# A change to a kernel

A Trainium2 kernel in Tile for eight cores. Each change is traced through the code before it is run; then its result is given, and at the end why.

## The inputs

From the reference program:

~~~python
D_MODEL = 1024
BATCH = 1
SEQ = 128
DEPTH = 1
DEC_BATCH = 1
DEC_SEQ = 1024
PAST_LEN = 128
GRID_W = 64
N_HEADS = 8
N_KV_HEADS = 2
HEAD_DIM = 128
GROUP = N_HEADS // N_KV_HEADS
ATTN_WIDTH = N_HEADS * HEAD_DIM
KV_WIDTH = N_KV_HEADS * HEAD_DIM
POOL_WINDOWS = (2, 4, 8, 16)
N_POOL_GROUPS = 4
POOL_GROUP_DIM = 128
POOL_WIDTH = N_POOL_GROUPS * POOL_GROUP_DIM
IN_WIDTH = ATTN_WIDTH + 2 * KV_WIDTH + POOL_WIDTH + 2 * D_MODEL
SPLITS = (ATTN_WIDTH, ATTN_WIDTH + KV_WIDTH, ATTN_WIDTH + 2 * KV_WIDTH,
          ATTN_WIDTH + 2 * KV_WIDTH + POOL_WIDTH, ATTN_WIDTH + 2 * KV_WIDTH + POOL_WIDTH + D_MODEL)
D_FF = 2816
N_MOD = 9
ROPE_THETA = 10000.0
Q_BLOCK = 128
LN_EPS = 1e-6
RMS_EPS = 1e-6
ALPHA = (2.0 * DEPTH) ** 0.25
BETA = (8.0 * DEPTH) ** -0.25
kernel_name = "hybrid_flow_prefix_gqa_pool_macaron"
~~~

The reference program's inputs, by name, type and shape, before any split over the cores:

~~~text
x_prompt: bfloat16 [1, 128, 1024]
x_sample: bfloat16 [1, 1024, 1024]
cache_k: bfloat16 [1, 1, 128, 2, 128]
cache_v: bfloat16 [1, 1, 128, 2, 128]
c: bfloat16 [1, 1024]
c_ctx: bfloat16 [1024]
w_mod: bfloat16 [1, 1024, 9216]
b_mod: bfloat16 [1, 9216]
ln_g: bfloat16 [1, 3, 1024]
ln_b: bfloat16 [1, 3, 1024]
ffn1_w1: bfloat16 [1, 1024, 5632]
ffn1_w2: bfloat16 [1, 2816, 1024]
w_in: bfloat16 [1, 1024, 4096]
q_norm_g: bfloat16 [1, 128]
k_norm_g: bfloat16 [1, 128]
pool_w: bfloat16 [1, 4, 128, 128]
pool_scale: bfloat16 [1, 512]
w_up_attn: bfloat16 [1, 1024, 1024]
w_up_pool: bfloat16 [1, 512, 1024]
w_out: bfloat16 [1, 1024, 1024]
ffn2_w1: bfloat16 [1, 1024, 5632]
ffn2_w2: bfloat16 [1, 2816, 1024]
~~~

## The kernel

This version passes the check below. Parts that the changes do not touch are left out, as marked.

~~~python
import numpy as np
from contextlib import ExitStack
import concourse.bass as bass
from concourse import libnrt, mybir
from concourse.masks import make_identity
BF = mybir.dt.bfloat16
F32 = mybir.dt.float32
ALU = mybir.AluOpType
ACTF = mybir.ActivationFunctionType
AX = mybir.AxisListType
ENG = mybir.EngineType
GROUPS = [list(range(8))]
ALPHA = 2.0**0.25
P = 128
# ... lines 15 to 20 stand in the diff
W_POOL = (2, 4, 8, 16)
PADW = 176
EDGE = 192
WBUFS = 18
# ... lines 25 to 32 left out
def _tables():
# ... lines 34 to 43 left out
    for g, w in enumerate(W_POOL):
# ... lines 45 to 51 left out
def kernel(tc, ins, outs):
    nc = tc.nc
    PE, DVE, ACT, POOL, SP = nc.tensor, nc.vector, nc.scalar, nc.gpsimd, nc.sync
# ... lines 55 to 60 left out
    with ExitStack() as st:
        sb = st.enter_context(tc.tile_pool(name="sb", bufs=1))
        wp = st.enter_context(tc.tile_pool(name="wp", bufs=WBUFS))
        tmp = st.enter_context(tc.tile_pool(name="tmp", bufs=2))
        ps = st.enter_context(tc.tile_pool(name="ps", bufs=4, space=bass.MemoryType.PSUM))
        ps2 = st.enter_context(tc.tile_pool(name="ps2", bufs=2, space=bass.MemoryType.PSUM))
        st.enter_context(tc.manual_schedule(engines={ENG.PE, ENG.SP, ENG.Activation, ENG.DVE, ENG.Pool}))
        def bank(name="bk"):
            return ps.tile([P, 512], F32, name=name, tag="bk")
        def big(name="s2"):
            return ps2.tile([P, 1024], F32, name=name, tag="s2")
# ... lines 72 to 77 left out
        specs, tiles, keys = [], [], {}
        def spec(key, src, a, b):
            keys[key] = len(specs)
            specs.append((src, a, b))
# ... lines 82 to 90 left out
        for c0 in (0, 256, 512, 768, 1536, 1792, 1024, 1280, *range(2048, 4096, 256)):
            spec(("in", c0), lambda c0=c0: winv[:, :, c0 : c0 + 256], KB, 256)
        for j in range(2):
            spec(("up", j), lambda j=j: wup[:, :, j * 512 : (j + 1) * 512], 4, 512)
        for j in range(4):
            spec(("ua", j), lambda j=j: wua[:, :, j * 256 : (j + 1) * 256], KB, 256)
        for j in range(4):
            spec(("wo", j), lambda j=j: wov[:, :, j * 256 : (j + 1) * 256], KB, 256)
# ... lines 99 to 105 stand in the diff
                n = len(tiles)
                if n in hooks:
                    hooks[n]()
                src, a, b = specs[n]
                t = wp.tile([P, a, b], BF, name="wt", tag="w")
                ins_ = SP.dma_start(out=t[:], in_=src())
# ... lines 112 to 120 left out
                loads.append(ins_.ins.name)
                tiles.append(t)
# ... lines 123 to 126 left out
        def prefetch(f):
            ACT.activation(dummy[:], eps[:], f)
# ... lines 129 to 137 left out
        SP.dma_start(out=wm1[:], in_=wm[:, :, bass.ds(pid_sp * 256, 256)])
        xs = sb.tile([P, 2, 1024], BF, name="xs", tag="xs")
        SP.dma_start(out=xs[:, 0, :], in_=ins["x_sample"][0, bass.ds(par * 128, 128)])
        SP.dma_start(out=xs[:, 1, :], in_=ins["x_sample"][0, bass.ds(((pid_sp + 1) & 1) * 128, 128)])
        xp = sb.tile([32, 1024], BF, name="xp", tag="xp")
        SP.dma_start(out=xp[0:16, :], in_=ins["x_prompt"][0, bass.ds(par * 16, 16)])
        SP.dma_start(out=xp[16:32, :], in_=ins["x_prompt"][0, bass.ds(((pid_sp + 1) & 1) * 16, 16)])
        ident = sb.tile([P, P], BF, name="ident")
# ... lines 146 to 148 left out
        ones_h = sb.tile([P, P], BF, name="ones_h")
# ... lines 150 to 192 left out
        ck = sb.tile([P, 256], BF, name="ck")
# ... lines 194 to 223 left out
        qg, qgs, kg = vT[:, 52:53], vT[:, 53:54], vT[:, 54:55]
# ... lines 225 to 248 left out
        xres = sb.tile([P, KB, T], F32, name="xres", tag="xres")
# ... lines 250 to 255 left out
        def mod2_recv():
            DVE.tensor_tensor(
                mod[:, 16:72, :],
                m2e[:].rearrange("p r (j s) -> p (r j) s", s=2),
                bmT[:, 16:72].unsqueeze(2).to_broadcast([P, 56, 2]),
                ALU.add,
            )
            for i, m in enumerate((2, 5, 8)):
                DVE.tensor_scalar(gate[:, i], modv(m), 0.5, None, ALU.mult)
        def mod2_gb():
            for i in range(2):
                sc1 = tmp.tile([P, KB, 2], F32, name="sc1")
                DVE.tensor_scalar(sc1[:], modv(4 + 3 * i), 1.0, None, ALU.add)
                DVE.tensor_tensor(GB[:, i, 0], sc1[:], lng(i).unsqueeze(2).to_broadcast([P, KB, 2]), ALU.mult)
                DVE.tensor_tensor(GB[:, i, 1], sc1[:], lnb(i).unsqueeze(2).to_broadcast([P, KB, 2]), ALU.mult)
                DVE.tensor_tensor(GB[:, i, 1], GB[:, i, 1], modv(3 + 3 * i), ALU.add)
                DVE.tensor_scalar(ares[:, i, 0], lng(i), ALPHA, None, ALU.mult)
                DVE.tensor_scalar(ares[:, i, 1], lnb(i), ALPHA, None, ALU.mult)
        def pair_send(cc, pieces):
            for arm in tc.SwitchCoreId([ENG.Pool], n=128):
                phys = int(arm) % 128
                peer = phys ^ 1
                mask = libnrt.get_dma_mask_from_physical(phys, peer)
# ... lines 279 to 297 stand in the diff
                    pg = tmp.tile([P, 4, 16], F32, name="pg")
                    DVE.tensor_tensor(pg[:], acc[:, :, m - a :], gate[:, i, sl, 1:2].to_broadcast([P, 4, 16]), ALU.mult)
                for d in range(4 * h, 4 * h + 4):
                    DVE.scalar_tensor_tensor(
                        r[:, d, a:m], acc[:, d % 4, 0 : m - a], gate[:, i, d, 0:1], xr[:, d, a:m], ALU.mult, ALU.add
                    )
                    if m < b and d == 4 * h:
                        DVE.tensor_tensor(r[:, sl, m:b], pg[:], xr[:, sl, m:b], ALU.add)
# ... lines 306 to 312 stand in the diff
            def stats(self, ch):
                for d in range(KB):
                    PE.matmul(
                        self.stv(ch),
                        ones_m[:],
                        self.rq[ch][:, d].rearrange("p s t -> p (s t)"),
                        start=d == 0,
# ... lines 320 to 343 stand in the diff
                        g_, b_ = GB[:, i, 0, d, 0:1], GB[:, i, 1, d, 0:1]
                        dst, src = out[:, d, 0 : m - a], r[:, d, a:m]
                    else:
                        g_, b_ = lng(i)[:, d : d + 1], lnb(i)[:, d : d + 1]
                        dst, src = final[:, d, :], r[:, d, a:b]
                    if how[d] == "A":
                        ACT.activation(dst, src, ACTF.Identity, bias=b_, scale=g_)
                    else:
                        {"V": DVE, "P": POOL}[how[d]].tensor_scalar(dst, src, g_, b_, ALU.mult, ALU.add)
                if out is not None and m < b:
                    pt = tmp.tile([P, KB, 16], F32, name="pt")
                    gv, bv = (GB[:, i, s, :, 1:2].to_broadcast([P, KB, 16]) for s in range(2))
                    POOL.tensor_tensor(pt[:], r[:, :, m:b], gv, ALU.mult)
                    POOL.tensor_tensor(out[:, :, m - a :], pt[:], bv, ALU.add)
        def affine_res(n, i, out):
            for d in range(KB):
                POOL.tensor_scalar(out[:, d, :], n[:, d, :], ares[:, i, 0, d : d + 1], ares[:, i, 1, d : d + 1], ALU.mult, ALU.add)
        def ffn_tail(i, g, ln, shared, extra=None, between=None):
# ... lines 362 to 364 left out
            def mm(dst, d, k, rhs, first, last):
                PE.matmul(dst, w2t[k // 2][:, k % 2, d * 128 : (d + 1) * 128], rhs, start=first, stop=last, skip_group_check=True)
            with tc.collective(replica_groups=GROUPS, alternate_barrier_sems=True, shared_outs=[pi[:], *shared], sems=2 if extra is None else 3) as cc:
                for h in range(2):
                    bs = [bank("pp"), bank("pp")]
                    for k in range(11):
                        for d in range(4):
                            mm(bs[d // 2][:, (d % 2) * T :][:, 0:T], 4 * h + d, k, g[:, k, 1, :], k == 0 and d % 2 == 0, k == 10)
                    for q in range(2):
                        dst = po[:, 4 * h + 2 * q : 4 * h + 2 * q + 2, :].rearrange("p d t -> p (d t)")
                        (DVE.tensor_copy, ACT.copy)[q](dst, bs[q][:, 0 : 2 * T])
                    sl = slice(4 * h, 4 * h + 4)
                    pair_send(cc, [(h, pi[:, sl, :].rearrange("p d t -> p (d t)"), po[:, sl, :].rearrange("p d t -> p (d t)"))])
                    if h == 0 and extra is not None:
                        wait_extra = extra(cc)
                if extra is not None:
                    wait_extra()
                if between is not None:
# ... lines 383 to 401 stand in the diff
                own(0, h)
# ... lines 403 to 413 stand in the diff
            DVE.tensor_tensor(ropek[:, 0:128], tab[:, 256:384], kgr[:], ALU.mult)
            DVE.tensor_tensor(ropek[:, 128:192], tab[:, 384:448], kgr[:, 64:128], ALU.mult)
            DVE.tensor_tensor(ropek[:, 192:256], tab[:, 448:512], kgr[:, 0:64], ALU.mult)
        g = sb.tile([P, 11, 2, T], BF, name="g", tag="g")
        for m in range(11):
            wa, wb = W((0, "a", m // 2)), W((0, "b", m // 2))
            ba, bb = bank("fa"), bank("fb")
            for b, wt in ((ba, wa), (bb, wb)):
                for k in range(KB):
                    PE.matmul(b[:, 0 : 2 * T], wt[:, k, (m % 2) * 128 :][:, 0:128], hx[:, :, k, :], start=k == 0, stop=k == KB - 1)
            sil = tmp.tile([P, 2 * T], F32, name="sil")
            ACT.activation(sil[:], ba[:, 0 : 2 * T], ACTF.Silu)
            DVE.tensor_tensor(g[:, m].rearrange("p w t -> p (w t)"), sil[:], bb[:, 0 : 2 * T], ALU.mult)
        prefetch(ACTF.Sqrt)
        def mod2_send(cc):
            mod_cols(wm2, 7, m2m[:])
            inc = cc.remote_dma_broadcast_einops(
# ... lines 431 to 441 stand in the diff
        xres2 = sb.tile([P, KB, T], F32, name="xres2", tag="xres2")
        def proj(wt, c0, dst, a, b):
            for k in range(KB):
                PE.matmul(dst[:, a:b], wt[:, k, c0 : c0 + 128], h2[:, k, a:b], start=k == 0, stop=k == KB - 1)
        qbig = [big("q"), big("q")]
        def qproj(j, ch):
            for u in range(2):
# ... lines 449 to 462 stand in the diff
        edge = sb.tile([P, EDGE], BF, name="edge")
        edges = sb.tile([P, 10, EDGE], BF, name="edges")
        POOL.memset(edges[:, 0, :], 0.0)
        POOL.memset(edges[:, 9, :], 0.0)
        kvp = sb.tile([P, 4, P], BF, name="kvp")
        kpT = sb.tile([P, 4, P], BF, name="kpT")
        def prompt_gather():
            for i in range(4):
                POOL.tensor_copy(kpT[:, i, :].rearrange("p (r t) -> p r t", r=8), edges[:, 1:9, 16 * i : 16 * i + 16])
        wk, wv = W(("in", 1024)), W(("in", 1280))
        kks = [bank("kk0")[:, 0:128], bank("kk1")[:, 0:128]]
        for hh in range(2):
            for k in range(KB):
                PE.matmul(kks[hh], h2[:, k, 0:128], wk[:, k, hh * 128 : (hh + 1) * 128], start=k == 0, stop=k == KB - 1)
        bv_ = bank("vv")
        for k in range(KB):
            PE.matmul(bv_[:, 0:256], h2[:, k, 0:128], wv[:, k, :], start=k == 0, stop=k == KB - 1)
        bp = bank("kvp")
        for i, wt in enumerate((wk, wv)):
            for hh in range(2):
                c0 = (2 * i + hh) * 16
                for k in range(KB):
                    PE.matmul(bp[:, c0 : c0 + 16], wt[:, k, hh * 128 : (hh + 1) * 128], h2[:, k, 128:144], start=k == 0, stop=k == KB - 1)
# ... lines 486 to 490 left out
        for hh in range(2):
            ACT.activation(junk[:], kks[hh], ACTF.Square, accum_out=kss[:, hh : hh + 1])
        def k_rope(hh):
            DVE.tensor_tensor(t1[:, hh], kks[hh], ropek[:, 0:128], ALU.mult)
            for a_, o_ in ((0, 64), (64, 0)):
                DVE.tensor_tensor(t2[:, hh, a_ : a_ + 64], kks[hh][:, o_ : o_ + 64], ropek[:, 128 + a_ : 192 + a_], ALU.mult)
        k_rope(0)
        DVE.tensor_scalar(kss[:], kss[:], 1.0 / 128, 1e-6, ALU.mult, ALU.add)
        DVE.tensor_tensor(t1[:, 0], t1[:, 0], t2[:, 0], ALU.add)
        DVE.reciprocal(kss[:], kss[:])
        ACT.activation(krs[:], kss[:], ACTF.Sqrt)
# ... lines 502 to 504 left out
        DVE.tensor_tensor(t1[:, 1], t1[:, 1], t2[:, 1], ALU.add)
        DVE.tensor_scalar(kb[:, 1], t1[:, 1], krs[:, 1:2], None, ALU.mult)
        ACT.copy(pay[:, 256:512], bv_[:, 0:256])
        sqk = sb.tile([P, 32], BF, name="sqk")
# ... lines 509 to 524 stand in the diff
            sw = tmp.tile([P, 2, 128], F32, name="rsw")
# ... lines 526 to 573 stand in the diff
        gpend = []
        def gates_act():
            while gpend:
                j, b = gpend.pop(0)
                ACT.activation(th[:, 2 * j : 2 * j + 2, :].rearrange("p u t -> p (u t)"), b[:, 0 : 2 * T], ACTF.Tanh, scale=0.5)
        def gates(j):
            wt = W(("in", 2048 + j * 256))
            b = bank()
            for u in range(2):
# ... lines 583 to 605 stand in the diff
            if r == 8:
                return cvv[:, kv * 128 : (kv + 1) * 128]
            return kvall[:, r, 256 + kv * 128 : 256 + (kv + 1) * 128]
        mxc = sb.tile([P, 8], F32, name="mxc")
        scs = sb.tile([P, 2, 512], F32, name="scs", tag="xs")
        def cache_scores(kv):
            b = bank("sc")
            for hq in range(4):
                PE.matmul(b[:, hq * 128 : (hq + 1) * 128], qT[:, kv * 4 + hq, 0:128], ckT[:, kv, :], start=True, stop=True)
            DVE.tensor_reduce(mxc[:, kv * 4 : kv * 4 + 4], b[:].rearrange("p (h t) -> p h t", h=4), AX.X, ALU.max)
            ACT.copy(scs[:, kv, :], b[:])
# ... lines 617 to 620 left out
        def scores(hd):
            kv, hq = divmod(hd, 4)
            if hd % 2 == 0:
                state["prc", hd // 2] = tmp.tile([P, 2, P], BF, name="prc")
            b = big("s")
            for r in range(8):
                PE.matmul(b[:, r * 128 : (r + 1) * 128], qT[:, hd, 0:128], kslice(kv, r), start=True, stop=True)
            mx = tmp.tile([P, 1], F32, name="mx")
            DVE.tensor_reduce(mx[:], b[:], AX.X, ALU.max)
            nmx = tmp.tile([P, 1], F32, name="nmx")
            DVE.tensor_scalar(nmx[:], mx[:], mxc[:, hd : hd + 1], nrsc[:, hd : hd + 1], ALU.max, ALU.mult)
            pr = sb.tile([P, 1024], BF, name="pr", tag="pr%d" % (hd % 3))
            sc_ = rsc[:, hd : hd + 1]
            ACT.activation(pr[:], b[:], ACTF.Exp, bias=nmx[:], scale=sc_, accum_out=sms[:, 0, hd : hd + 1])
            ACT.activation(
                state["prc", hd // 2][:, hd % 2],
                scs[:, kv, hq * 128 : (hq + 1) * 128],
                ACTF.Exp,
                bias=nmx[:],
                scale=sc_,
                accum_out=sms[:, 1, hd : hd + 1],
            )
            state["pr", hd] = pr
        def transposes(hd):
            pr = state["pr", hd]
            b = ps.tile([P, 8, P], BF, name="ptp", tag="bk")
            for r in range(8):
                PE.transpose(b[:, r, :], pr[:, r * 128 : (r + 1) * 128], ident[:])
            pT = sb.tile([P, 8, P], BF, name="pT", tag="pT%d" % (hd % 4))
            DVE.tensor_copy(pT[:], b[:])
            state["pT", hd] = pT
        def cache_transposes(i):
            h = slice(2 * i, 2 * i + 2)
            b = ps.tile([P, 2, P], BF, name="ptc", tag="bk")
            for u in range(2):
                PE.transpose(b[:, u, :], state["prc", i][:, u], ident[:])
            pTc = tmp.tile([P, 2, P], BF, name="pTc")
            ACT.copy(pTc[:], b[:])
            state["pTc", i] = pTc
            DVE.tensor_tensor(rs[:, h], sms[:, 0, h], sms[:, 1, h], ALU.add)
            DVE.reciprocal(rs[:, h], rs[:, h])
        def pv(i):
            kv = i // 2
# ... lines 664 to 672 left out
        def o_transposes(i):
            b = ps.tile([P, 2, P], BF, name="oT", tag="bk")
            for u in range(2):
                PE.transpose(b[:, u, :], state["ob", i][:, u], ident[:])
            DVE.tensor_copy(oT[:, 2 * i : 2 * i + 2, 0:128], b[:])
# ... lines 678 to 684 left out
        def prompt_scores(kv):
            b = bank("sp")
            PE.matmul(b[0:64, 0:128], qp[:, kv * 4 : kv * 4 + 4, :].rearrange("p h t -> p (h t)"), kpT[:, kv, :], start=True, stop=True)
            nm = tmp.tile([64, 1], F32, name="nmp")
            DVE.tensor_reduce(nm[:], b[0:64, 0:128], AX.X, ALU.max)
            DVE.tensor_scalar(nm[:], nm[:], nrsc[0:64, 8 + kv : 9 + kv], None, ALU.mult)
            pp = tmp.tile([64, P], F32, name="pp")
            sp_ = tmp.tile([64, 1], F32, name="sp_")
            ACT.activation(pp[:], b[0:64, 0:128], ACTF.Exp, bias=nm[:], scale=rsc[0:64, 8 + kv : 9 + kv], accum_out=sp_[:])
            state["pp", kv] = pp, sp_
        def prompt_norm(kv):
            pp, sp_ = state["pp", kv]
            DVE.reciprocal(sp_[:], sp_[:])
            ppb = tmp.tile([64, P], BF, name="ppb")
            DVE.tensor_scalar(ppb[:], pp[:], sp_[:], None, ALU.mult)
            state["ppb", kv] = ppb
        def prompt_t(kv):
            bt = ps.tile([P, 64], BF, name="ppt", tag="bk")
# ... lines 703 to 712 left out
        def pooling():
# ... lines 714 to 725 left out
            POOL.tensor_tensor(s4[:, :, 0:n], s2[:, 1:4, 0:n], s2[:, 1:4, 2 : n + 2], ALU.add)
            n -= 4
            POOL.tensor_tensor(s8[:, :, 0:n], s4[:, 1:3, 0:n], s4[:, 1:3, 4 : n + 4], ALU.add)
            n -= 8
            POOL.tensor_tensor(s16[:, :, 0:n], s8[:, 1:2, 0:n], s8[:, 1:2, 8 : n + 8], ALU.add)
            pl = sb.tile([P, 4, T], F32, name="pl", tag="rq0")
            for g_, sg in enumerate((s2, s4, s8, s16)):
                hw = W_POOL[g_] // 2
                POOL.tensor_tensor(pl[:, g_, 0:128], sg[:, 0, 8 - hw : 136 - hw], cnt[:, g_, 0:128], ALU.mult)
                POOL.tensor_tensor(pl[:, g_, 128:144], sg[:, 0, 152 - hw : 168 - hw], cnt[:, g_, 128:144], ALU.mult)
            POOL.tensor_tensor(plb[:, :, 0:128], pl[:, :, 0:128], pinb[:, :, 8:136], ALU.subtract)
            POOL.tensor_tensor(plb[:, :, 128:144], pl[:, :, 128:144], pinb[:, :, 152:168], ALU.subtract)
        def pool_mm():
            for g0 in range(0, 4, 2):
                b = bank("pw")
                for u in range(2):
                    PE.matmul(b[:, u * T : (u + 1) * T], pw[:, g0 + u, :], plb[:, g0 + u, :], start=True, stop=True)
                for u in range(2):
                    ACT.activation(plo[:, g0 + u, :], b[:, u * T : (u + 1) * T], ACTF.Copy, scale=pscf[:, g0 + u : g0 + u + 1])
        mg = sb.tile([P, KB, T], BF, name="mg", tag="h2b")
        upt = sb.tile([P, KB, T], F32, name="upt", tag="r")
        def up_pool(m):
            b = bank("u")
            for k in range(4):
# ... lines 750 to 814 stand in the diff
            for k in range(k0, k1):
                PE.matmul(
                    dst, W(("ua", m // 2))[:, k, (m % 2) * 128 : (m % 2 + 1) * 128], oT[:, k, :], start=k == 0, stop=k == KB - 1, skip_group_check=True
                )
        udst = [uacc[m // 2][:, (m % 2) * 512 :][:, 0:T] for m in range(4)]
        ua_mm(udst[0], 0, 0, 6)
        pv(3)
# ... lines 822 to 831 stand in the diff
            for m in (m0, m0 + 1):
                ua_out(m, udst[m])
        for m in range(4, KB):
# ... lines 835 to 846 stand in the diff
                for k in range(KB):
# ... lines 848 to 872 stand in the diff
                wt = W((1, nm, m // 2))
                bv = b[:, 0 : 2 * T].rearrange("p (w t) -> p w t", w=2)
                for hxc, (a, e) in ((hxA, CH[0]), (hxB, CH[1])):
                    for k in range(KB):
                        PE.matmul(bv[:, :, a:e], wt[:, k, (m % 2) * 128 :][:, 0:128], hxc[:, :, k, :], start=k == 0, stop=k == KB - 1)
            sil = tmp.tile([P, 2 * T], F32, name="sil")
            ACT.activation(sil[:], ba[:, 0 : 2 * T], ACTF.Silu)
            DVE.tensor_tensor(g[:, m].rearrange("p w t -> p (w t)"), sil[:], bb[:, 0 : 2 * T], ALU.mult)
# ... lines 881 to 892 stand in the diff
        xres3 = sb.tile([P, KB, T], F32, name="xres3", tag="xres")
# ... lines 894 to 920 stand in the diff
                if rank == 0:
                    if ch == 0:
                        cc.wait_entry_barrier(synchronizes=[yallA[:], *(t[:] for t in yallB)])
                    else:
                        cc.wait_inc(cc.sems[0], 80, acquire=[yallA[:]], expected_ns=3000)
                        cc.wait_inc(cc.sems[1], 80, acquire=[t[:] for t in yallB], expected_ns=3000)
# ... lines 927 to 948 stand in the diff
~~~

## The check

Each version is built for the chip and then run in the instruction-level simulator with its race detector on. The run must end, and the outputs must be finite and agree with the reference within bounds. A version can fail by a data race, a semaphore race, a deadlock, NaN or inf, wrong values, a read of memory that it has not written, or a refusal by the build. The simulator fills memory that was never written with NaN and refuses most reads of bytes that still belong to an earlier tile. Tile gives a tile its slot at its first write; tiles of one tag take their slots in the order in which the code first writes them, while other ready work may be reordered; a deadlock over slots is found when the kernel is built. The race detector takes semaphore waits and drains, with what follows from them, as order. Queue order serves between TensorE's matmuls and transposes, except in the row-tile case below; on another engine it does not order a compute instruction's write after an earlier compute instruction's read, whatever the distance. It also counts as data races, when nothing orders them, two engines on one PSUM bank and 32-partition quadrant, reads included; two matmuls from different row tiles of one tiling mode into one bank and quadrant; and two Pool instructions in which different Q7 cores both read or both write the same 16 partitions, the cores being counted from each operand's start partition. A wait on an engine's compute instruction covers its earlier compute instructions. Most reads of SBUF or PSUM bytes last written under another tensor's name are refused, padding included.

## Change 1, to the kernel above

~~~diff
--- before.py
+++ after.py
@@ -15,6 +15,7 @@
 KB = 8
 T = 144
 CH = ((0, 80), (80, 144))
+CH_OUT = ((0, 96), (96, 144))
 DFF = 2816
 HF = DFF // 2
 SCALE = 128.0**-0.5
@@ -99,7 +100,7 @@
         ffn_specs(1)
         hooks, gates_on = {}, {}
         loads = []
-        cap = [keys[("ua", 0)]]
+        cap = [keys[("up", 0)]]
         def W(key):
             i = keys[key]
             while len(tiles) < min(cap[0], i + WBUFS):
@@ -279,19 +280,16 @@
                 for s, dst, src in pieces:
                     cc.remote_dma(dst, src, remote_sem=cc.sems[s], pid=peer % 8, routing_id=arm.pa.rid, dma_engine_mask=mask)
         class LN:
-            def __init__(self, i, xres):
-                self.i, self.xres = i, xres
+            def __init__(self, i, xres, chunks=CH):
+                self.i, self.xres, self.ch = i, xres, chunks
                 self.r = sb.tile([P, KB, T], F32, name="r", tag="r")
-                self.rq = [sb.tile([P, KB, 2, b - a], BF, name="rq", tag="rq%d" % c) for c, (a, b) in enumerate(CH)]
+                self.rq = [sb.tile([P, KB, 2, b - a], BF, name="rq", tag="rq%d" % c) for c, (a, b) in enumerate(chunks)]
                 self.st = bank("st")
             def stv(self, ch):
-                n = CH[ch][1] - CH[ch][0]
-                return self.st[:, 0 : 2 * n] if ch == 0 else self.st[:, 160 : 160 + 2 * n]
-            def blocks(self, ch, accs):
-                for h, acc in enumerate(accs):
-                    self.block(ch, h, acc)
+                n0, n1 = (2 * (b - a) for a, b in self.ch)
+                return self.st[:, 0:n0] if ch == 0 else self.st[:, n0 : n0 + n1]
             def block(self, ch, h, acc):
-                i, r, xr, (a, b) = self.i, self.r, self.xres, CH[ch]
+                i, r, xr, (a, b) = self.i, self.r, self.xres, self.ch[ch]
                 m = min(b, 128)
                 if m < b:
                     sl = slice(4 * h, 4 * h + 4)
@@ -306,7 +304,7 @@
                     if d % 2:
                         self.square(ch, d - 1)
             def square(self, ch, d):
-                a, b = CH[ch]
+                a, b = self.ch[ch]
                 src = self.r[:, d : d + 2, a:b]
                 ACT.activation(self.rq[ch][:, d : d + 2, 1, :], src, ACTF.Square)
                 POOL.tensor_copy(self.rq[ch][:, d : d + 2, 0, :], src)
@@ -320,24 +318,27 @@
                         stop=d == KB - 1,
                         skip_group_check=True,
                     )
-            def finish(self, ch, out=None, final=None):
-                i, (a, b) = self.i, CH[ch]
-                n, m = b - a, min(b, 128)
+            def norm(self, ch):
+                a, b = self.ch[ch]
+                n = b - a
                 st_, r = self.stv(ch), self.r
                 mu = st_[:, 0:n]
-                m2 = tmp.tile([P, 80], F32, name="m2")[:, 0:n]
+                m2 = tmp.tile([P, 96], F32, name="m2")[:, 0:n]
                 ACT.activation(m2, mu, ACTF.Square)
-                var = tmp.tile([P, 80], F32, name="var")[:, 0:n]
+                var = tmp.tile([P, 96], F32, name="var")[:, 0:n]
                 DVE.tensor_tensor(var, st_[:, n : 2 * n], m2, ALU.subtract)
                 DVE.tensor_scalar(var, var, 0.0, None, ALU.max)
-                sd = tmp.tile([P, 80], F32, name="sd")[:, 0:n]
+                sd = tmp.tile([P, 96], F32, name="sd")[:, 0:n]
                 ACT.activation(sd, var, ACTF.Sqrt, bias=eps[:])
                 DVE.tensor_tensor(r[:, :, a:b], r[:, :, a:b], mu.unsqueeze(1).to_broadcast([P, KB, n]), ALU.subtract)
-                rstd = tmp.tile([P, 80], F32, name="rstd")[:, 0:n]
-                DVE.reciprocal(rstd, sd)
+                self.rstd = tmp.tile([P, 96], F32, name="rstd")[:, 0:n]
+                DVE.reciprocal(self.rstd, sd)
+            def apply(self, ch, out=None, final=None):
+                i, r, (a, b) = self.i, self.r, self.ch[ch]
+                n, m = b - a, min(b, 128)
                 for h in range(2):
                     sl = slice(4 * h, 4 * h + 4)
-                    DVE.tensor_tensor(r[:, sl, a:b], r[:, sl, a:b], rstd.unsqueeze(1).to_broadcast([P, 4, n]), ALU.mult)
+                    DVE.tensor_tensor(r[:, sl, a:b], r[:, sl, a:b], self.rstd.unsqueeze(1).to_broadcast([P, 4, n]), ALU.mult)
                 how = "APAVAPVV" if final is not None or m == b else "AVAVAVAV"
                 for d in range(KB):
                     if out is not None:
@@ -383,19 +384,16 @@
                     between()
                 cc.wait_inc(cc.sems[0], 16, acquire=[pi[:, 0:4, :]], expected_ns=3000)
                 cc.wait_inc(cc.sems[1], 16, acquire=[pi[:, 4:8, :]], expected_ns=3000)
-            accA, accB = [bank("accA0"), bank("accA1")], bank("accB")
-            av = [
-                [accA[h][:, 0:320].rearrange("p (d t) -> p d t", d=4) for h in range(2)],
-                [accB[:, 256 * h : 256 * h + 256].rearrange("p (d t) -> p d t", d=4) for h in range(2)],
-            ]
+            accs = [[big("accA0"), big("accA1")], [bank("accB0"), bank("accB1")]]
+            ns = [b - a for a, b in ln.ch]
+            av = [[accs[c][h][:, 0 : 4 * ns[c]].rearrange("p (d t) -> p d t", d=4) for h in range(2)] for c in range(2)]
             def own(ch, h):
-                a, b = CH[ch]
+                a, b = ln.ch[ch]
                 for d in range(4):
                     for k in range(11):
-                        first = k == 0 and d == 0 and (ch == 0 or h == 0)
-                        mm(av[ch][h][:, d, :], 4 * h + d, k, g[:, k, 0, a:b], first, False)
+                        mm(av[ch][h][:, d, :], 4 * h + d, k, g[:, k, 0, a:b], k == 0 and d == 0, False)
             def add(ch, h):
-                a, b = CH[ch]
+                a, b = ln.ch[ch]
                 for d in range(4 * h, 4 * h + 4):
                     PE.matmul(av[ch][h][:, d % 4, :], ident[:], pi[:, d, a:b], start=False, stop=True, skip_group_check=True)
             for h in range(2):
@@ -403,11 +401,12 @@
                 add(0, h)
                 ln.block(0, h, av[0][h])
             own(1, 0)
+            add(1, 0)
             ln.stats(0)
+            ln.block(1, 0, av[1][0])
             own(1, 1)
-            add(1, 0)
             add(1, 1)
-            return av[1]
+            return av[1][1]
         def aux_tables():
             DVE.tensor_scalar(ropeq[:, 0:128], tab[:, 0:128], qg, None, ALU.mult)
             DVE.tensor_scalar(ropeq[:, 128:256], tab[:, 128:256], qgs, None, ALU.mult)
@@ -431,11 +430,16 @@
                 m2e[:], m2m[:].rearrange("p j s -> p (j s)"), remote_sem=cc.sems[2], repeat="R p f -> S p R f"
             )
             return lambda: cc.wait_inc(cc.sems[2], inc, acquire=[m2e[:]])
+        ckT = sb.tile([P, 2, P], BF, name="ckT")
         def between():
             mod2_recv()
             vec_t()
             mod2_gb()
             aux_tables()
+            b = ps.tile([P, 2, P], BF, name="ckp", tag="bk")
+            for hh in range(2):
+                PE.transpose(b[:, hh, :], ck[:, hh * 128 : (hh + 1) * 128], ident[:])
+            DVE.tensor_copy(ckT[:], b[:])
         ln = LN(0, xres)
         accB = ffn_tail(0, g, ln, [m2e[:]], mod2_send, between)
         h2 = sb.tile([P, KB, T], BF, name="h2", tag="h2")
@@ -449,14 +453,17 @@
                 proj(W(("in", j * 256)), u * 128, qbig[j // 2][:, (j % 2) * 512 + u * T :][:, 0:T], *CH[ch])
         def pin(j, ch):
             proj(W(("in", 1536 + j // 2 * 256)), (j % 2) * 128, qbig[j // 2][:, (j % 2) * 512 + 2 * T :][:, 0:T], *CH[ch])
-        ln.finish(0, h2[:, :, 0:80])
-        for j in range(4):
+        ln.norm(0)
+        ln.apply(0, h2[:, :, 0:80])
+        ln.block(1, 1, accB)
+        for j in range(3):
             qproj(j, 0)
-        ln.blocks(1, accB)
         ln.stats(1)
+        qproj(3, 0)
         for j in range(4):
             pin(j, 0)
-        ln.finish(1, h2[:, :, 80:T])
+        ln.norm(1)
+        ln.apply(1, h2[:, :, 80:T])
         n1 = ln.r
         pay = sb.tile([P, 512], BF, name="pay")
         kvall = sb.tile([P, 8, 512], BF, name="kvall", tag="kvall")
@@ -509,16 +516,17 @@
         ACT.activation(sqk[:], bp[:, 0:32], ACTF.Square)
         qT = sb.tile([P, 8, P], BF, name="qT", tag="qT")
         sqq = sb.tile([P, 8, P], BF, name="sqq", tag="po")
-        sqp = sb.tile([P, 8, 16], BF, name="sqp")
+        sqp = sb.tile([P, 12, 16], BF, name="sqp")
+        POOL.memset(sqp[:, 8:12, :], 1.0)
         qp = sb.tile([P, 8, 16], BF, name="qp")
         cosb = ropeq[:, 0:128].unsqueeze(1).to_broadcast([P, 2, 128])
         sinb = ropeq[:, 128:256].unsqueeze(1).to_broadcast([P, 2, 128])
         qf = [sb.tile([P, 2, 3 * T], F32, name="qf", tag=("xres", "xT")[i]) for i in range(2)]
         pinb = sb.tile([P, 4, PADW], F32, name="pinb")
-        def q_in(j):
-            qproj(j, 1)
-            pin(j, 1)
+        def q_copy(j):
             ACT.copy(qf[j // 2][:, j % 2, :], qbig[j // 2][:, (j % 2) * 512 :][:, 0 : 3 * T])
+        def q_prompt(i):
+            return qf[i][:, :, 0 : 2 * T].rearrange("p j (h t) -> p j h t", h=2)[:, :, :, 128:144]
         def q_out(j):
             hs = slice(2 * j, 2 * j + 2)
             v = qf[j // 2][:, j % 2, 0 : 2 * T].rearrange("p (h t) -> p h t", h=2)
@@ -526,48 +534,57 @@
             ACT.copy(sw[0:64], v[64:128, :, 0:128])
             ACT.copy(sw[64:128], v[0:64, :, 0:128])
             POOL.tensor_tensor(sqq[:, hs, :], v[:, :, 0:128], v[:, :, 0:128], ALU.mult)
-            POOL.tensor_tensor(sqp[:, hs, :], v[:, :, 128:144], v[:, :, 128:144], ALU.mult)
+            if j % 2:
+                v_ = q_prompt(j // 2)
+                POOL.tensor_tensor(sqp[:, 2 * j - 2 : 2 * j + 2, :].rearrange("p (j h) t -> p j h t", j=2), v_, v_, ALU.mult)
             c_ = tmp.tile([P, 2, 128], F32, name="rc")
             DVE.tensor_tensor(c_[:], v[:, :, 0:128], cosb, ALU.mult)
             DVE.tensor_tensor(sw[:], sw[:], sinb, ALU.mult)
-            DVE.tensor_scalar(qp[:, hs, :], v[:, :, 128:144], qg, None, ALU.mult)
             DVE.tensor_tensor(qT[:, hs, 0:128], c_[:], sw[:], ALU.add)
-        q_in(0)
+        qproj(0, 1)
         bt = ps.tile([P, 2, P], BF, name="kt", tag="bk")
         for hh in range(2):
             PE.transpose(bt[:, hh, :], kb[:, hh], ident[:])
         last = DVE.tensor_copy(pay[:, 0:256], bt[:].rearrange("p h d -> p (h d)"))
         gates_on[cap[0]] = last.ins.name
         cap[0] = len(specs)
-        q_in(1)
+        pin(0, 1)
+        q_copy(0)
+        qproj(1, 1)
+        pin(1, 1)
+        q_copy(1)
         bs = bank("kss")
         PE.matmul(bs[:, 0:32], ones_h[:], sqk[:], start=True, stop=True)
         with tc.collective(replica_groups=GROUPS, alternate_barrier_sems=True, shared_outs=[kvall[:], edges[:, 1:9, :]], sems=2) as cc:
             inc = cc.remote_dma_broadcast_einops(kvall[:], pay[:], remote_sem=cc.sems[0], repeat="R p f -> S p R f")
+            q_out(0)
+            qproj(2, 1)
+            pin(2, 1)
+            q_copy(2)
+            q_out(1)
             pms = sb.tile([P, 32], F32, name="pms")
             DVE.tensor_scalar(pms[:], bs[:, 0:32], 1e-6, None, ALU.add)
             DVE.reciprocal(pms[:], pms[:])
+            qproj(3, 1)
+            pin(3, 1)
+            q_copy(3)
             ACT.activation(pms[:], pms[:], ACTF.Sqrt)
-            q_out(0)
-            q_in(2)
+            q_out(2)
+            DVE.tensor_copy(edge[:, 32:64], bp[:, 32:64])
             DVE.scalar_tensor_tensor(edge[:, 0:32], bp[:, 0:32], kg, pms[:], ALU.mult, ALU.mult)
-            DVE.tensor_copy(edge[:, 32:64], bp[:, 32:64])
-            q_out(1)
-            q_in(3)
-            pe_v = edge[:, 64:192].rearrange("p (g s e) -> p g s e", g=4, s=2)
+            pe_v = edge[:, 64:192].rearrange("p (g e) -> p g e", g=4)
             for i in range(2):
                 gs, src = slice(2 * i, 2 * i + 2), qf[i][:, :, 2 * T :]
-                DVE.tensor_copy(pe_v[:, gs, 0, 0:8], src[:, :, 0:8])
-                DVE.tensor_copy(pe_v[:, gs, 0, 8:16], src[:, :, 120:128])
-                DVE.tensor_copy(pe_v[:, gs, 1, :], src[:, :, 128:144])
+                DVE.tensor_copy(pe_v[:, gs, 0:8], src[:, :, 0:8])
+                DVE.tensor_copy(pe_v[:, gs, 8:32], src[:, :, 120:144])
+            q_out(3)
             inc2 = cc.remote_dma_broadcast_einops(edges[:, 1:9, :], edge[:], remote_sem=cc.sems[1], repeat="R p f -> S p R f")
-            q_out(2)
-            q_out(3)
             cc.wait_inc(cc.sems[0], inc, acquire=[kvall[:]])
             for i in range(2):
                 gs, src = slice(2 * i, 2 * i + 2), qf[i][:, :, 2 * T :]
                 POOL.tensor_copy(pinb[:, gs, 8:136], src[:, :, 0:128])
                 POOL.tensor_copy(pinb[:, gs, 152:168], src[:, :, 128:144])
+                POOL.tensor_scalar(qp[:, 4 * i : 4 * i + 4, :].rearrange("p (j h) t -> p j h t", j=2), q_prompt(i), qg, None, ALU.mult)
             cc.wait_inc(cc.sems[1], inc2, acquire=[edges[:, 1:9, :]])
             prompt_gather()
         th = sb.tile([P, 16, T], BF, name="th", tag="g")
@@ -583,23 +600,19 @@
                 proj(wt, u * 128, b[:, u * T : (u + 1) * T], 0, T)
             gpend.append((j, b))
         gates(0)
+        gates(1)
         bss = bank("ssq")
         for hd in range(8):
             PE.matmul(bss[:, hd : hd + 1], sqq[:, hd, 0:128], ones_h[:, 0:1], start=True, stop=True)
         for kv in range(2):
-            PE.matmul(bss[0:64, 8 + kv : 9 + kv], sqp[:, kv * 4 : kv * 4 + 4, :].rearrange("p h t -> p (h t)"), ones_h[:, 0:1], start=True, stop=True)
+            PE.matmul(bss[:, 8 + kv : 9 + kv], sqp[:, kv * 4 : kv * 4 + 8, :].rearrange("p h t -> p (h t)"), ones_h[:, 0:1], start=True, stop=True)
         rsc = sb.tile([P, 10], F32, name="rsc")
         nrsc = sb.tile([P, 10], F32, name="nrsc")
-        for p0, c0, c1 in ((P, 0, 8), (64, 8, 10)):
-            DVE.tensor_scalar(rsc[0:p0, c0:c1], bss[0:p0, c0:c1], 1e-6, None, ALU.add)
-            DVE.reciprocal(rsc[0:p0, c0:c1], rsc[0:p0, c0:c1])
-            ACT.activation(rsc[0:p0, c0:c1], rsc[0:p0, c0:c1], ACTF.Sqrt, scale=1.0 / 128)
-            DVE.tensor_scalar(nrsc[0:p0, c0:c1], rsc[0:p0, c0:c1], -1.0, None, ALU.mult)
-        ckT = sb.tile([P, 2, P], BF, name="ckT")
-        b = ps.tile([P, 2, P], BF, name="ckp", tag="bk")
-        for hh in range(2):
-            PE.transpose(b[:, hh, :], ck[:, hh * 128 : (hh + 1) * 128], ident[:])
-        DVE.tensor_copy(ckT[:], b[:])
+        DVE.tensor_scalar(rsc[:], bss[:, 0:10], 1e-6, None, ALU.add)
+        DVE.reciprocal(rsc[:], rsc[:])
+        ACT.activation(rsc[:], rsc[:], ACTF.Sqrt, scale=1.0 / 128)
+        prefetch(ACTF.Exp)
+        DVE.tensor_scalar(nrsc[:], rsc[:], -1.0, None, ALU.mult)
         def kslice(kv, r):
             return kvall[:, r, kv * 128 : (kv + 1) * 128]
         def vslice(kv, r):
@@ -750,65 +763,62 @@
                 PE.matmul(b[:, 0:T], W(("up", m // 4))[:, k, (m % 4) * 128 : (m % 4 + 1) * 128], plo[:, k, :], start=k == 0, stop=k == 3)
             DVE.scalar_tensor_tensor(upt[:, m, :], th[:, 8 + m, :], 1.0, b[:, 0:T], ALU.add, ALU.mult)
         cache_scores(0)
-        cache_scores(1)
-        gates(1)
-        gates_act()
+        scores(0)
         pooling()
         affine_res(n1, 0, xres2)
-        scores(0)
-        gates(2)
         scores(1)
         gates_act()
-        gates(3)
+        cache_scores(1)
+        gates(2)
         scores(2)
         transposes(0)
         gates_act()
-        gates(4)
+        gates(3)
         prompt_kv()
         scores(3)
         transposes(1)
+        gates_act()
         cache_transposes(0)
-        gates_act()
-        gates(5)
-        prompt_scores(0)
+        gates(4)
         scores(4)
         transposes(2)
         gates_act()
         pv(0)
-        gates(6)
+        prompt_scores(0)
+        gates(5)
+        scores(5)
+        transposes(3)
+        gates_act()
+        cache_transposes(1)
+        o_transposes(0)
         prompt_norm(0)
         prompt_scores(1)
-        scores(5)
-        transposes(3)
-        cache_transposes(1)
-        gates_act()
-        o_transposes(0)
-        gates(7)
-        prompt_norm(1)
+        gates(6)
         scores(6)
         transposes(4)
         gates_act()
         pv(1)
+        prompt_norm(1)
         prompt_t(0)
         prompt_t(1)
-        pool_mm()
+        gates(7)
         scores(7)
         transposes(5)
+        gates_act()
         cache_transposes(2)
         o_transposes(1)
         prompt_pv(0)
         prompt_pv(1)
-        for m in range(3):
-            up_pool(m)
+        pool_mm()
         transposes(6)
         pv(2)
         prefetch(ACTF.Sqrt)
-        for m in range(3, 6):
+        for m in range(4):
             up_pool(m)
         transposes(7)
         cache_transposes(3)
         o_transposes(2)
-        for m in range(6, 8):
+        for m in range(4, 8):
             up_pool(m)
         uacc = [big("ua"), big("ua")]
         def ua_mm(dst, m, k0, k1):
@@ -822,10 +832,17 @@
         for m in range(1, 4):
             ua_mm(udst[m], m, 0, 6)
         o_transposes(3)
+        pend = []
         def ua_out(m, dst):
-            ua = tmp.tile([P, T], F32, name="ua")
+            ua = sb.tile([P, T], F32, name="ua", tag="ua%d" % (m % 4))
             DVE.scalar_tensor_tensor(ua[:], th[:, m, :], 1.0, dst, ALU.add, ALU.mult)
-            DVE.tensor_tensor(mg[:, m, :], ua[:], upt[:, m, :], ALU.add)
+            if m % 2 == 0:
+                POOL.tensor_tensor(mg[:, m, :], ua[:], upt[:, m, :], ALU.add)
+            while pend:
+                n, u_ = pend.pop()
+                DVE.tensor_tensor(mg[:, n, :], u_[:], upt[:, n, :], ALU.add)
+            if m % 2:
+                pend.append((m, ua))
         for m0 in (0, 2):
             for m in (m0, m0 + 1):
                 ua_mm(udst[m], m, 6, 8)
@@ -835,12 +852,10 @@
             dst = bank("u")[:, 0:T]
             ua_mm(dst, m, 0, 8)
             ua_out(m, dst)
+        DVE.tensor_tensor(mg[:, 7, :], pend[0][1][:], upt[:, 7, :], ALU.add)
         ln = LN(1, xres2)
-        wacc = [bank("woA"), bank("woA"), bank("woB")]
-        wv_ = [
-            [wacc[h][:, 0:320].rearrange("p (d t) -> p d t", d=4) for h in range(2)],
-            [wacc[2][:, 256 * h : 256 * h + 256].rearrange("p (d t) -> p d t", d=4) for h in range(2)],
-        ]
+        wacc = [[big("woA0"), big("woA1")], [bank("woB0"), bank("woB1")]]
+        wv_ = [[wacc[c][h][:, 0 : 4 * (b - a)].rearrange("p (d t) -> p d t", d=4) for h in range(2)] for c, (a, b) in enumerate(CH)]
         def wo(ch, h):
             a, b = CH[ch]
             for d in range(4 * h, 4 * h + 4):
@@ -848,25 +863,36 @@
                     PE.matmul(wv_[ch][h][:, d % 4, :], W(("wo", d // 2))[:, k, (d % 2) * 128 :][:, 0:128], mg[:, k, a:b], start=k == 0, stop=k == KB - 1)
         hxA = sb.tile([P, 2, KB, 80], BF, name="hxA", tag="hx")
         hxB = sb.tile([P, 2, KB, 64], BF, name="hxB", tag="xT")
-        wo(0, 0)
-        wo(0, 1)
-        ln.blocks(0, wv_[0])
+        for h in range(2):
+            wo(0, h)
+            ln.block(0, h, wv_[0][h])
         wo(1, 0)
         ln.stats(0)
+        ln.block(1, 0, wv_[1][0])
         wo(1, 1)
-        ln.finish(0, hxA[:, 0])
+        ln.norm(0)
+        ln.apply(0, hxA[:, 0])
+        ln.block(1, 1, wv_[1][1])
         g = sb.tile([P, 11, 2, T], BF, name="g", tag="g")
+        nparts = [0]
         def w1_part(m, part, w):
-            bg = big("f")
             hxc, (a, b) = (hxA, hxB)[part], CH[part]
             n = b - a
-            for o, nm in ((0, "a"), (512, "b")):
+            nparts[0] += 1
+            if nparts[0] % 3 == 0:
+                bas = [bank("f")[:, 0:n], bank("f")[:, 0:n]]
+            else:
+                bg = big("f")
+                bas = [bg[:, 0:n], bg[:, 512 : 512 + n]]
+            for bb, nm in zip(bas, ("a", "b")):
                 wt = W((1, nm, m // 2))
                 for k in range(KB):
-                    PE.matmul(bg[:, o : o + n], wt[:, k, (m % 2) * 128 :][:, 0:128], hxc[:, w, k, :], start=k == 0, stop=k == KB - 1)
-            sil = tmp.tile([P, 2 * T], F32, name="sil")
-            ACT.activation(sil[:, 0:n], bg[:, 0:n], ACTF.Silu)
-            DVE.tensor_tensor(g[:, m, w, a:b], sil[:, 0:n], bg[:, 512 : 512 + n], ALU.mult)
+                    PE.matmul(bb, wt[:, k, (m % 2) * 128 :][:, 0:128], hxc[:, w, k, :], start=k == 0, stop=k == KB - 1)
+            def out():
+                sil = tmp.tile([P, 2 * T], F32, name="sil", bufs=3)
+                ACT.activation(sil[:, 0:n], bas[0], ACTF.Silu)
+                DVE.tensor_tensor(g[:, m, w, a:b], sil[:, 0:n], bas[1], ALU.mult)
+            return out
         def w1_all(m):
             ba, bb = bank("fa"), bank("fb")
             for b, nm in ((ba, "a"), (bb, "b")):
@@ -881,12 +907,16 @@
         flat = lambda ap: ap.rearrange("p k t -> p (k t)")
         with tc.collective(replica_groups=GROUPS, alternate_barrier_sems=True, shared_outs=[hxA[:, 1], hxB[:, 1]], sems=2) as cc:
             pair_send(cc, [(0, flat(hxA[:, 1]), flat(hxA[:, 0]))])
-            ln.blocks(1, wv_[1])
+            part_outs = [w1_part(0, 0, 0), w1_part(1, 0, 0)]
             ln.stats(1)
-            ln.finish(1, hxB[:, 0])
+            ln.norm(1)
             prefetch(ACTF.Silu)
-            for m in range(5):
-                w1_part(m, 0, 0)
+            part_outs.append(w1_part(2, 0, 0))
+            for f in part_outs:
+                f()
+            ln.apply(1, hxB[:, 0])
+            for m in range(3, 5):
+                w1_part(m, 0, 0)()
             pair_send(cc, [(1, flat(hxB[:, 1]), flat(hxB[:, 0]))])
             cc.wait_inc(cc.sems[0], 16, acquire=[hxA[:, 1]], expected_ns=3000)
             cc.wait_inc(cc.sems[1], 16, acquire=[hxB[:, 1]], expected_ns=3000)
@@ -894,27 +924,25 @@
         affine_res(ln.r, 1, xres3)
         for part, w in ((0, 1), (1, 0), (1, 1)):
             for m in range(5):
-                w1_part(m, part, w)
+                w1_part(m, part, w)()
         for m in range(5, 11):
             w1_all(m)
         prefetch(ACTF.Sqrt)
-        ln = LN(2, xres3)
+        ln = LN(2, xres3, CH_OUT)
         accB = ffn_tail(1, g, ln, [])
-        yallA = sb.tile([80, 8, 1024], BF, name="yallA", tag="kvall")
+        yallA = sb.tile([96, 8, 1024], BF, name="yallA", tag="kvall")
         yallB = [wp.tile([P, 2, 1024], BF, name="yallB", tag="w") for _ in range(4)]
         ys = [sb.tile([P, 1024], BF, name="ysA", tag="qT"), sb.tile([P, 1024], BF, name="ysB", tag="pr0")]
+        y = [sb.tile([P, KB, b - a], BF, name="y", tag=("h2", "h2b")[c]) for c, (a, b) in enumerate(CH_OUT)]
         def output(ch):
-            a, b = CH[ch]
-            n = b - a
-            y = sb.tile([P, KB, n], BF, name="y", tag=("h2", "h2b")[ch])
-            ln.finish(ch, None, y)
+            n = y[ch].shape[2]
             for h, copy in enumerate((DVE.tensor_copy, ACT.copy)):
                 bt = ps.tile([P, 512], BF, name="yst", tag="bk")
                 for d in range(4):
-                    PE.transpose(bt[0:n, d * 128 : (d + 1) * 128], y[:, 4 * h + d, :], ident[:])
+                    PE.transpose(bt[0:n, d * 128 : (d + 1) * 128], y[ch][:, 4 * h + d, :], ident[:])
                 copy(ys[ch][0:n, h * 512 : (h + 1) * 512], bt[0:n, :])
         def root_send(cc, ch):
-            n = CH[ch][1] - CH[ch][0]
+            n = CH_OUT[ch][1] - CH_OUT[ch][0]
             for arm in tc.SwitchCoreId([ENG.Pool], n=512):
                 rank = arm.logical % 8
                 phys = int(arm) % 128
@@ -927,22 +955,27 @@
                     continue
                 root = libnrt.logical_to_physical_core_id(arm.logical - rank, arm.node_id_4, trn_type="TRN2")
                 mask = libnrt.get_dma_mask_from_physical(phys, root)
-                dst = yallA[:, rank, :] if ch == 0 else yallB[rank // 2][0:64, rank % 2, :]
+                dst = yallA[:, rank, :] if ch == 0 else yallB[rank // 2][0:48, rank % 2, :]
                 cc.remote_dma(dst, ys[ch][0:n, :], remote_sem=cc.sems[ch], pid=root % 8, routing_id=arm.pa.rid, dma_engine_mask=mask)
         with tc.collective(replica_groups=GROUPS, alternate_barrier_sems=True, shared_outs=[yallA[:], *(t[:] for t in yallB)], sems=2) as cc:
+            ln.norm(0)
+            ln.apply(0, None, y[0])
+            ln.block(1, 1, accB)
             output(0)
             root_send(cc, 0)
-            ln.blocks(1, accB)
             ln.stats(1)
+            ln.norm(1)
+            ln.apply(1, None, y[1])
             output(1)
             root_send(cc, 1)
         with tc.If(pid_sp == 0):
-            SP.dma_start(out=outs[1][0, 0:80], in_=ys[0][0:80, :])
+            n = CH_OUT[0][1]
+            SP.dma_start(out=outs[1][0, 0:n], in_=ys[0][0:n, :])
             so = outs[1][0].rearrange("(r p) f -> p r f", p=P)
-            SP.dma_start(out=so[0:80, 1:8, :], in_=yallA[:, 1:8, :])
-            SP.dma_start(out=outs[1][0, 80:128], in_=ys[1][0:48, :])
-            SP.dma_start(out=outs[0][0, 0:16], in_=ys[1][48:64, :])
+            SP.dma_start(out=so[0:n, 1:8, :], in_=yallA[:, 1:8, :])
+            SP.dma_start(out=outs[1][0, n:128], in_=ys[1][0 : 128 - n, :])
+            SP.dma_start(out=outs[0][0, 0:16], in_=ys[1][128 - n : 144 - n, :])
             for i in range(4):
                 r0 = max(1, 2 * i)
-                SP.dma_start(out=so[80:128, r0 : 2 * i + 2, :], in_=yallB[i][0:48, r0 - 2 * i : 2, :])
-                SP.dma_start(out=outs[0][0].rearrange("(r p) f -> p r f", p=16)[:, r0 : 2 * i + 2, :], in_=yallB[i][48:64, r0 - 2 * i : 2, :])
+                SP.dma_start(out=so[n:128, r0 : 2 * i + 2, :], in_=yallB[i][0 : 128 - n, r0 - 2 * i : 2, :])
+                SP.dma_start(out=outs[0][0].rearrange("(r p) f -> p r f", p=16)[:, r0 : 2 * i + 2, :], in_=yallB[i][128 - n : 144 - n, r0 - 2 * i : 2, :])
~~~

### Trace

1. Inventory, in diff order.
   - CH_OUT (96+48) is added; the weight cap drops from ("ua",0) to ("up",0).
   - LN takes chunks; `stv` is repacked; `finish` splits into `norm` and `apply`; scratch widens from 80 to 96.
   - ffn_tail: accumulators become two `big` tiles and two banks; `add(1,0)` and `block(1,0)` move up.
   - `ckT` moves into `between()`.
   - q phase: `q_in` is split, `sqp` grows to 12 slots, `qp` moves to Pool, edge copies are fused.
   - bss is computed over 128 rows; the attention order is changed.
   - `ua_out` is split over Pool and DVE; wo accumulators change.
   - `w1_part` is deferred, with `sil` at bufs=3.
   - Output chunks become 96/48.

2. Weight cap. Specs run 16 "in" blocks, then up, ua, wo, so the cap falls from relative index 18 to 16. Does any W call before the lift need more? The calls are the first FFN and "in" keys, all below 16. The lift stores `gates_on[cap[0]] = last.ins.name`, and `last` is the DVE copy of kt, fed by kb and ident, none of them loads at or above 16. The next call, pin(0,1), has relative index 4 and loads up to 21. Tile 21 reuses the slot of tile 1, whose last reader qproj(1,1) comes later on PE but needs only weights already loaded. SP waits; no cycle.

3. LN geometry. `stv` with CH gives 0:160 and 160:288; with CH_OUT, 0:192 and 192:288; both lie in one 512-column bank. `stats(1)` starts with a bit clear, when chunk 0's group is complete and its data stays. `norm` sets `self.rstd` and `apply` of the same chunk always runs before the next `norm`, in all three uses. Scratch is cut to n = 80, 64, 96 or 48, within 96.

4. ffn_tail accumulators. A chunk-0 half holds 4×80=320 or 4×96=384 columns, inside the first bank of a `big`; a chunk-1 half holds 256 or 192 in a bank. `k == 0 and d == 0` now starts each of the four. Does d=1 write correctly without start? The Trainium skill's PSUM page says a matmul without `first_mm` overwrites where the bit is clear, and d=0's start cleared the whole bank. Every half has its own bank, so no start clears a partner's bits. `block(1,0)` on DVE reads accB0 while PE writes accB1: different banks.

5. Slots there. bk has four: accB0, st and accB1 are three live tiles after the pp and ckp tiles are read. s2 has two: accA0 and accA1, read by `block(0,h)` before qbig is first written. `block(1,1,accB)` after `apply(0)` gets `av[1][1]`, the half not yet processed; `stats(1)` follows it. Closed.

6. ckT. `between()` runs after the pp matmuls and transposes `ck` with `ident`. ck's load is in the left-out lines after its declaration, so whether it precedes cannot be read here; tracked dependencies would order a load already issued. The first reader, cache_scores(0), comes much later than the copy.

7. q phase. `q_out(1)` reads `q_prompt(0)`, i.e. both halves of qf[0]: q_copy(0) and q_copy(1) precede it. `q_out(3)` follows q_copy(2) and q_copy(3). For j=1 the target is sqp 0:4, for j=3 it is 4:8. The view is [P,2,2,16], three free dims, all SBUF, as Pool needs. The same bytes, all 128 columns covered, with 0:64 written by two DVE operations before the broadcast. `qp` 0:4 and 4:8 are written before prompt_scores.

8. bss. kv=0 uses sqp 0:8, kv=1 uses 4:12; 8:12 holds the memset 1.0. Output rows 64 to 127 of columns 8 and 9 are finite positives, never used since prompt_scores takes `[0:64]`. Rows 0 to 63 keep the old meaning. No unwritten PSUM row is read in `bss[:, 0:10]`.

9. Attention order. scores(0) and scores(1) need only cache_scores(0) (kv=0); cache_scores(1) precedes scores(4). gates(0), gates(1), bss and sc occupy four banks; bss is drained by DVE and sc by DVE and ACT before later writers need them, and gates_act after scores(1) frees the rest.
   - pr has three tags: transposes(0) precedes scores(3), transposes(4) precedes scores(7).
   - prc has two: cache_transposes(0) precedes scores(4), cache_transposes(1) precedes scores(6).
   - pT has four: pv(0) precedes transposes(4), pv(1) precedes transposes(6).
   - gates 0 to 7 each appear once, and the final gates_act follows gates(7), before up_pool reads th[8+m].

10. ua_out. m=0 goes to Pool; m=1 is pended; m=2 goes to Pool and then pops 1; m=7 remains and is written after the loop. All eight rows of mg are written; tags ua0..3 recur four trips later, with readers already emitted. Operands are SBUF, as Pool needs.

11. Deferred w1. Parts 1 and 2 take both s2 slots after woA is read by blocks; part 3 takes two bk banks, with woB read and st done in norm(1). Part 4 needs an s2 slot; the `f()` calls come before it. No circular wait. Each closure holds its own n, a, b and bas. `sil` with bufs=3 shares a name with tiles at the default two; what the builder does about mixed counts is not printed, and no step shows a refusal.

12. Output. yallA is 96 rows and `so[0:n,1:8]` matches; yallB rows 0:32 go to tokens 96:128 and 32:48 to the prompt; ys likewise. The 80 in wait_inc serves both chunks, formerly 80 and 64 rows, so it is not a row count. Were it to follow engine counts, 96 and 48 divide by 16 and 8 as 80 and 64 do. root_send uses 0:48 for chunk 1 with n=48.

13. Space grows by a few KiB (rq0 512 bytes, scratch 512, ua and sil about 1.1 KiB each); the total cannot be formed.

14. Weighing. No fault follows from the printed lines. The riskiest new access is the full-height read `bss[:, 0:10]`, closed by the memset of `sqp[:, 8:12, :]` and the 128-row matmul. Residual doubts are ck's unseen load, the mixed sil count and space. The forecast is a pass.

Verdict before the run: it passes the check (chance of passing: 77 in 100).

### Result

The version was refused by the build.

~~~text
AssertionError: In a pool, same tags must have the same bufs, align_bytes and offset, but bufs 3 != 2 or align_bytes 32 != 32 or offset None != None for sil
~~~

## Trying a fix

The message says that tiles of one tag in a pool must agree in bufs, align_bytes and offset, and for `sil` gives bufs 3 against 2. The alignment (32 and 32) and the offset (None and None) agree. No `sil` call gives a tag, so the name serves as one. The first FFN and `w1_all` take the default of `tmp`, 2. The change writes `bufs=3` in the `out()` closure of `w1_part` only, and this line sets off the refusal. Step 11 noticed the mixed count but drew no refusal from it. All three calls need one count. Putting 3 on the other two keeps the third slot and adds one 288-column float32 slot, 1152 bytes per partition; a separate tag would add three. No other printed tile call names its own `bufs`.

~~~diff
--- before.py
+++ after.py
@@ -421,5 +421,5 @@
                 for k in range(KB):
                     PE.matmul(b[:, 0 : 2 * T], wt[:, k, (m % 2) * 128 :][:, 0:128], hx[:, :, k, :], start=k == 0, stop=k == KB - 1)
-            sil = tmp.tile([P, 2 * T], F32, name="sil")
+            sil = tmp.tile([P, 2 * T], F32, name="sil", bufs=3)
             ACT.activation(sil[:], ba[:, 0 : 2 * T], ACTF.Silu)
             DVE.tensor_tensor(g[:, m].rearrange("p w t -> p (w t)"), sil[:], bb[:, 0 : 2 * T], ALU.mult)
@@ -902,5 +902,5 @@
                     for k in range(KB):
                         PE.matmul(bv[:, :, a:e], wt[:, k, (m % 2) * 128 :][:, 0:128], hxc[:, :, k, :], start=k == 0, stop=k == KB - 1)
-            sil = tmp.tile([P, 2 * T], F32, name="sil")
+            sil = tmp.tile([P, 2 * T], F32, name="sil", bufs=3)
             ACT.activation(sil[:], ba[:, 0 : 2 * T], ACTF.Silu)
             DVE.tensor_tensor(g[:, m].rearrange("p w t -> p (w t)"), sil[:], bb[:, 0 : 2 * T], ALU.mult)
~~~

All three `sil` calls now ask for 3 buffers of the same shape, so the assertion has nothing left to compare unequal. An added slot cannot create a wait. The third slot was part of the change, but the build stopped before the pool totals were seen, so SBUF space is the main risk. A fault behind the refusal, such as the unseen load of `ck` or the 96-row chunk in the output, remains possible; the printed orders show none. Chance of passing: 79 in 100.

The patched version passed the check.

The run confirms that one count on all three `sil` calls cures the refusal and that the new space total fits; it was not run on a chip. The third slot is kept and nothing of the change is given up, at the price of 1152 bytes per partition. Both hunks were run together, so neither is proven alone. The printed code shows no other place to mend.

## Why change 1 failed

The rule comes from the message: within one pool, all tiles of one tag must have the same bufs, align_bytes and offset. In this kernel a tile that gives no tag takes its name as one, wherever in the code it is traced. Before the change, the call in `w1_part` took the default of `tmp` as the first FFN loop and `w1_all` do, so all of them agreed without naming a count.

On a chip. The build refuses this version, so no program exists and nothing reaches a chip.

The trace in hindsight. Step 11 reached the very line and let it go: it noted that "`sil` with bufs=3 shares a name with tiles at the default two" and closed with "no step shows a refusal". Tiles of one tag share one set of slots, so one tag cannot have both two and three, and that was reason enough to doubt the line. Step 14 then listed the point as a residual doubt and still forecast a pass; its "No fault follows from the printed lines" is false, since the three `sil` calls are printed and do not agree.

Step 12 is loose: it offers that 96 and 48 rows "divide by 16 and 8 as 80 and 64 do". All four divide by 16, and the row counts give no reason for the awaited total to change. They do not fix an engine count either: the sends pass a `dma_engine_mask` whose value is not printed, and seven senders at 16 each would make 112, not 80. The patched version passed with the total left at 80 for both chunks.

To carry over. When a change passes bufs= or an alignment on one tile of a pool, find every other tile of that pool with the same tag (its name, where it gives no tag) and compare these settings, the pool's default slot count included; a mismatch is refused at build.
